# Transformer block: feed-forwards, gated recurrence with convolution, cross-attention, final norm

A Trainium2 kernel in raw Bass, and a series of changes to it. Each change is traced through the code, then its result is given.

Packed weight units pass through four slots: the sync queue loads `raw`, the scalar engine copies the float32r high part into `wh`, and the Pool engine writes the remainder into `wl`. TensorE multiplies split operands with three matmuls per product into four rotating PSUM banks. The vector engine, for some groups together with the scalar engine, empties each group, and `group_read`, which starts at 4, counts the groups read. The phases are a feed-forward, a mixing phase, cross-attention over a memory input, a second feed-forward and a final norm; their buffers overlay one another through `ExitStack` scopes that are closed and reused. Explicit semaphore counts order the engines, so each reuse of bytes has to be covered by a wait.

## The inputs

The reference program's inputs, by name, type and shape:

~~~text
x: float32 [1, 512, 1024]
mem: float32 [1, 256, 1024]
ffn1_norm: float32 [1, 1024]
ffn1_w_gu: float32 [1, 1024, 5632]
ffn1_w_down: float32 [1, 2816, 1024]
mix_norm: float32 [1, 1024]
w_in: float32 [1, 1024, 3584]
lb_logits: float32 [2, 512]
hg_norm: float32 [1, 128]
conv_w: float32 [1, 3, 512]
conv_norm: float32 [1, 512]
w_out: float32 [1, 1024, 1024]
xa_norm: float32 [1, 1024]
mem_norm: float32 [1, 1024]
xa_wq: float32 [1, 1024, 1024]
xa_wkv: float32 [1, 1024, 2048]
xa_wo: float32 [1, 1024, 1024]
ffn2_norm: float32 [1, 1024]
ffn2_w_gu: float32 [1, 1024, 5632]
ffn2_w_down: float32 [1, 2816, 1024]
final_norm: float32 [1024]
~~~

## The kernel

This version passes the check below. Parts that the changes do not touch are left out, as marked.

~~~python
import concourse.bass as bass
from concourse import mybir
from contextlib import ExitStack
D = 1024
T = 512
KC = D // 128
FF = 2816
FC = FF // 128
HEADS = 4
CC = 4
M = 256
XH = 4
CHUNK = 64
NCH = T // CHUNK
TT = T // 128
EPS = 1e-6
SLOTS = 4
UNIT = 1024
DOWN_SPLIT = [8, 8, 6]
LEVELS = [32, 16, 8, 4, 2, 1]
NL = len(LEVELS) + 1
U_FFN1 = 0
N_UP = 2 * FC
N_DOWN = KC * len(DOWN_SPLIT)
U_DOWN1 = U_FFN1 + N_UP
U_MIX = U_DOWN1 + N_DOWN
MIX_SLOTS = [("f", 0), ("q", 0), ("v", 0), ("v", 1), ("v", 2), ("v", 3),
             ("f", 1), ("q", 1), ("g", 0), ("B", 0), ("C", 0), ("u", 0),
             ("f", 2), ("q", 2), ("g", 1), ("B", 1), ("C", 1), ("u", 1),
             ("f", 3), ("q", 3), ("g", 2), ("B", 2), ("C", 2), ("u", 2), ("g", 3), ("B", 3), ("C", 3), ("u", 3)]
U_WOUT = U_MIX + len(MIX_SLOTS)
U_KT = U_WOUT + KC
XA_ORDER = [("q", 0), ("q", 1), ("vx", 0), ("S", 0), ("vx", 1), ("q", 2), ("T", 0), ("q", 3), ("O", 0),
            ("q", 4), ("S", 1), ("q", 5), ("q", 6), ("T", 1), ("S", 2), ("O", 1), ("q", 7), ("T", 2), ("S", 3), ("O", 2)]
XU = {}
_u = U_KT + KC
for _s in XA_ORDER:
    if _s[0] in ("q", "vx"):
        XU[_s] = _u
        _u += 4 if _s[0] == "vx" else 1
U_WO = _u
U_FFN2 = U_WO + KC
U_DOWN2 = U_FFN2 + N_UP
NU = U_DOWN2 + N_DOWN
PARAMS = {}
_at = 0
for _n, _w in (("ffn1", KC), ("mix", KC), ("xa", KC), ("ffn2", KC), ("final", KC), ("mem", KC),
               ("hgn", 1), ("convn", CC), ("convw", 3 * CC), ("lb", 2 * HEADS)):
    PARAMS[_n] = _at
    _at += _w
NPAR = _at
HEAD_START = [0, 6, 12, 18]
HEAD_STEPS = [("A", 0), ("L", 0), ("L", 1), ("L", 2), ("K", 0), ("Q", 0), ("S", 0), ("O", 0), ("N", 0)]
STEPS = [[(kind, h, a) for h in range(HEADS) for r, (kind, a) in enumerate(HEAD_STEPS) if HEAD_START[h] + r == at]
         for at in range(len(MIX_SLOTS))]
def block_kernel(nc, w_all, x_t, mem_t, params, consts_mask, ident_d, out):
    f32 = mybir.dt.float32
    f32r = mybir.dt.float32r
    u8 = mybir.dt.uint8
    ALU = mybir.AluOpType
    ACT = mybir.ActivationFunctionType
    AX = mybir.AxisListType
    MULT, ADD, SUB = ALU.mult, ALU.add, ALU.subtract
    ctx = ExitStack()
    with ctx:
        def sb(name, shape, dt=f32, where=ctx):
            return where.enter_context(nc.sbuf_tensor(name, shape, dt))
        def sem(name):
            return ctx.enter_context(nc.semaphore(name))
        raw = sb("raw", [128, SLOTS, UNIT])
        wh = sb("wh", [128, SLOTS, UNIT], f32r)
# ... lines 72 to 74 left out
        xl = sb("xl", [128, KC, T], f32r)
        rstd = sb("rstd", [128, T])
        acc = sb("acc", [128, T])
        sq = sb("sq", [128, 2, T])
        gbuf = sb("gbuf", [128, 2, T])
        ubuf = sb("ubuf", [128, 2, T])
        convV, lf = ubuf[:, 0, :], ubuf[:, 1, :]
        ones = sb("ones", [128, 128])
        ident = sb("ident", [128, 128])
# ... lines 84 to 87 left out
        eps, one = few[:, 0:1], few[:, 1:2]
        cols = sb("cols", [128, 2, TT])
        ffn_mem = ExitStack()
        hid_h = sb("hid_h", [128, FC * T], f32r, ffn_mem)
# ... lines 92 to 99 left out
        V = sb("V", [128, TT, 512], f32, mix_mem)
        b = sb("b", [128, T], f32, mix_mem)
        restart = sb("restart", [128, T], f32, mix_mem)
        X = sb("X", [128, 2, T], f32, mix_mem)
        attn = sb("attn", [128, TT, 128], f32, mix_mem)
        eb = sb("eb", [128, T], f32, mix_mem)
        kd = sb("kd", [128, T], f32, mix_mem)
        kdT = sb("kdT", [128, TT, 128], f32, mix_mem)
        S = sb("S", [128, NCH - 1, 128], f32, mix_mem)
        osq = sb("osq", [128, T], f32, mix_mem)
        onrm = sb("onrm", [128, T], f32, mix_mem)[:, :]
        convB = sb("convB", [128, T], f32, mix_mem)
        convC = sb("convC", [128, T], f32, mix_mem)
        convU = sb("convU", [128, 2 + T], f32, mix_mem)
        convO = sb("convO", [128, CC, T], f32, mix_mem)
        mix_mem.close()
        xa_mem = ExitStack()
        kTh = sb("kTh", [128, KC, M], f32r, xa_mem)
        kTl = sb("kTl", [128, KC, M], f32r, xa_mem)
        vxh = sb("vxh", [128, 2, D], f32r, xa_mem)
        vxl = sb("vxl", [128, 2, D], f32r, xa_mem)
        smax = sb("smax", [128, TT], f32, xa_mem)
        ssum = sb("ssum", [128, TT], f32, xa_mem)
        kv_mem = ExitStack()
        memf = sb("memf", [128, KC, M], f32, kv_mem)
        mh = sb("mh", [128, KC, M], f32r, kv_mem)
        ml = sb("ml", [128, KC, M], f32r, kv_mem)
        kv_mem.close()
        qhl = sb("qhl", [128, 2, 2, 2, T], f32r, xa_mem)
        pTh = sb("pTh", [128, 2, T], f32r, xa_mem)
        pTl = sb("pTl", [128, 2, T], f32r, xa_mem)
        P = ubuf[:, :, :].rearrange("p a t -> p (a t)").rearrange("p (t m) -> p t m", m=M)
        xa_mem.close()
        bank = [ctx.enter_context(nc.psum_tensor(f"bank{i}", [128, 512], f32)) for i in range(4)]
        score_bank = [ctx.enter_context(nc.psum_tensor(f"score{i}", [128, 512], f32)) for i in range(2)]
        o_bank = ctx.enter_context(nc.psum_tensor("o_bank", [128, 512], f32))
        n_bank = ctx.enter_context(nc.psum_tensor("n_bank", [128, 512], f32))
        raw_loaded = [sem(f"raw_loaded{i}") for i in range(SLOTS)]
        x_loaded = [sem(f"x_loaded{i}") for i in range(KC)]
        par_loaded = sem("par_loaded")
        mask_loaded = sem("mask_loaded")
        ident_loaded = sem("ident_loaded")
        mem_loaded = sem("mem_loaded")
        out_stored = sem("out_stored")
        hi_ready = sem("hi_ready")
        lo_ready = sem("lo_ready")
        unit_used = sem("unit_used")
# ... lines 147 to 151 left out
        acc_clear = sem("acc_clear")
        n_done = sem("n_done")
        rms_ready = sem("rms_ready")
        silu_ready = sem("silu_ready")
        hid_new = sem("hid_new")
        hid_hi = sem("hid_hi")
        hid_lo = sem("hid_lo")
        dve_step = sem("dve_step")
        consts_ready = sem("consts_ready")
        lb_diff = sem("lb_diff")
        lb_exp = sem("lb_exp")
        act_step = sem("act_step")
        lb_ready = sem("lb_ready")
        k_ready = sem("k_ready")
        act_out = sem("act_out")
        lf_ready = sem("lf_ready")
        diff_ready = sem("diff_ready")
        exp_ready = sem("exp_ready")
        score_in = sem("score_in")
        score_done = sem("score_done")
        score_read = sem("score_read")
        kd_ready = sem("kd_ready")
        qd_ready = sem("qd_ready")
        kdT_ready = sem("kdT_ready")
        S_ready = sem("S_ready")
        o_done = sem("o_done")
        o_read = sem("o_read")
        osq_ready = sem("osq_ready")
        cat_new = sem("cat_new")
        cat_hi = sem("cat_hi")
        cat_lo = sem("cat_lo")
# ... lines 183 to 188 left out
        kv_hi = sem("kv_hi")
        q_hi = sem("q_hi")
        q_lo = sem("q_lo")
        xs_done = sem("xs_done")
        xmax_ready = sem("xmax_ready")
        p_exp = sem("p_exp")
        p_ready = sem("p_ready")
        pt_hi = sem("pt_hi")
        pt_lo = sem("pt_lo")
        gain = {n: PARAMS[n] for n in ("ffn1", "mix", "xa", "ffn2", "final", "mem")}
        def pcol(name, i):
            return par[:, PARAMS[name] + i:PARAMS[name] + i + 1]
        DIFFS = len(LEVELS) + 1
        EXPS = DIFFS + 1
        FN = {s_: i for i, s_ in enumerate([s_ for s_ in MIX_SLOTS if s_[0] in "qfg"])}
        G_UP1 = 0
        G_DOWN1 = G_UP1 + N_UP
        G_MIX = G_DOWN1 + KC
        SLOT_GROUP, g = [], G_MIX
        for kind, i in MIX_SLOTS:
            if kind == "v":
                SLOT_GROUP.append(g - (i if i else 0))
                g += 4 if i == 0 else 0
                if i:
                    SLOT_GROUP[-1] = SLOT_GROUP[-2]
            else:
                SLOT_GROUP.append(g)
                g += 1
        G_V = SLOT_GROUP[MIX_SLOTS.index(("v", 0))]
        G_WOUT = g
        G_KT = G_WOUT + KC
        XG, g = {}, G_KT + KC
        for step in XA_ORDER:
            if step[0] in ("q", "vx"):
                XG[step] = g
                g += 2 if step[0] == "vx" else 1
        G_WO = g
        G_UP2 = G_WO + KC
        G_DOWN2 = G_UP2 + N_UP
        X_GROUP = [None, G_DOWN1, G_WOUT, G_WO, G_DOWN2]
        Q_X0, Q_X1, Q_CONV, Q_X2, Q_X3, Q_X4 = 0, 8, 16, 20, 28, 36
        n_uses = ["ffn1", "mix", "mixcol"]
        for steps_ in STEPS:
            n_uses += [(kind, h) for kind, h, _ in steps_ if kind in ("Q", "S", "N")]
        n_uses += ["conv", "mem", "xa"]
        n_uses += [(kind, i) for kind, i in XA_ORDER + [("T", 3), ("O", 3)] if kind in ("T", "O")]
        n_uses += ["ffn2", "final"]
        N = {n: i for i, n in enumerate(n_uses)}
        roots = [n for n in n_uses if isinstance(n, str) or n[0] == "N"]
        R = {n: i for i, n in enumerate(roots)}
        def score_no(h, a):
            return NL * h + a
        block = ctx.enter_context(nc.Block())
        @block.sync
        def _(sp):
            for u in range(SLOTS):
                sp.dma_start(raw[:, u, :], w_all[u, :, :]).then_inc(raw_loaded[u], 16)
                if u == 0:
                    sp.dma_start(par[:, :], params).then_inc(par_loaded, 16)
            with sp.Fori(1, NU // SLOTS) as i:
                for c in range(SLOTS):
                    sp.wait_ge(lo_ready, i * SLOTS + (c - SLOTS + 1))
                    sp.dma_start(raw[:, c, :], w_all[bass.ds(i * SLOTS + c, 1), :, :].rearrange("a p n -> p (a n)"))\
                      .then_inc(raw_loaded[c], 16)
            for m in range(KC):
                sp.wait_ge(cat_new, KC + m + 1)
                sp.dma_start(out[m, :, :], x[:, m, :]).then_inc(out_stored, 16)
            sp.wait_ge(out_stored, 16 * KC)
        @block.gpsimd
        def _(pool):
            with pool.Fori(0, NU // SLOTS) as i:
                for c in range(SLOTS):
                    pool.wait_ge(hi_ready, i * SLOTS + (c + 1))
                    nc.gpsimd.tensor_tensor(wl[:, c, :], raw[:, c, :], wh[:, c, :].bitcast(f32), SUB)\
                        .then_inc(lo_ready, 1)
        @block.scalar
        def _(act):
            def hi(u, slot=None, use=None):
                slot = u % SLOTS if slot is None else slot
                use = u // SLOTS if use is None else use
                act.wait_ge(raw_loaded[slot], (use + 1) * 16)
                if not (isinstance(u, int) and u < SLOTS):
                    act.wait_ge(unit_used, u + (1 - SLOTS))
                nc.scalar.activation(wh[:, slot, :], raw[:, slot, :], ACT.Copy).then_inc(hi_ready, 1)
            def ahead(u, i=None, base=0):
                if i is None:
                    if u + SLOTS < NU:
                        hi(u + SLOTS)
                else:
                    hi(i + (u + SLOTS), (u + SLOTS) % SLOTS, None)
            def ahead_loop(first, i4, c):
                u = first + c + SLOTS
                slot = u % SLOTS
                act.wait_ge(raw_loaded[slot], i4 * (16 // SLOTS) + 16 * (u // SLOTS + 1))
                act.wait_ge(unit_used, i4 + (u + 1 - SLOTS))
                nc.scalar.activation(wh[:, slot, :], raw[:, slot, :], ACT.Copy).then_inc(hi_ready, 1)
            def square(src, n, width=T):
                if n >= 2 if isinstance(n, int) else True:
                    act.wait_ge(sq_added, n - 1)
                slot = n % 2
                nc.scalar.activation(sq[:, slot, 0:width], src, ACT.Square).then_inc(sq_ready, 1)
            def new_x(phase, m, qn, split=True, i=None):
                off = 0 if i is None else i * 4
                chunk = m if i is None else None
                xs = x[:, m, :] if i is None else x[:, bass.ds(i * 4 + m, 1), :].rearrange("p a t -> p (a t)")
                if i is not None:
                    pass
                elif phase > 0:
                    act.wait_ge(group_read, X_GROUP[phase] + m + 5)
                else:
                    act.wait_ge(x_loaded[m], 16)
                if split:
                    name = ["ffn1", "mix", "xa", "ffn2"][phase]
                    if i is None:
                        dst, gcol = xh[:, m, :], pcol(name, m)
                    else:
                        dst = xh[:, bass.ds(i * 4 + m, 1), :].rearrange("p a t -> p (a t)")
                        gcol = par[:, bass.ds(i * 4 + (gain[name] + m), 1)]
                    nc.scalar.activation(dst, xs, ACT.Copy, scale=gcol).then_inc(x_hi, 1)
                if i is None and qn + m >= 2:
                    act.wait_ge(sq_added, qn + m - 1)
                nc.scalar.activation(sq[:, (qn + m) % 2, :], xs, ACT.Square).then_inc(sq_ready, 1)
            def root(name, dst, src, width):
                act.wait_ge(n_done, N[name] + 1)
                nc.scalar.activation(dst, src, ACT.Sqrt, bias=eps, scale=1.0 / width).then_inc(rms_ready, 1)
            def root_of(name, width=D, cols_=T):
                act.wait_ge(n_done, N[name] + 1)
                nc.scalar.activation(rstd[:, 0:cols_], n_bank[:, 0:cols_], ACT.Sqrt, bias=eps,
                                           scale=1.0 / width)\
                    .then_inc(rms_ready, 1)
            def ffn(first, last, norm, which):
                u0, g0, hb = (U_FFN1, G_UP1, 0) if which == 0 else (U_FFN2, G_UP2, FC)
                def up(i, j):
                    ahead_loop(u0, i * 4, 2 * j)
                    act.wait_ge(group_read, i * 4 + (g0 + 2 * j + 5))
                    nc.scalar.activation(gbuf[:, j, :], gbuf[:, j, :], ACT.Silu).then_inc(silu_ready, 1)
                    act.wait_ge(hid_new, i * 2 + (hb + j + 1))
                    ahead_loop(u0, i * 4, 2 * j + 1)
                    nc.scalar.activation(hid_h[:, bass.ds(i * (2 * T) + j * T, T)], ubuf[:, j, :], ACT.Copy)\
                        .then_inc(hid_hi, 1)
                act_first = True
                for j in range(2):
                    if j == 0:
                        ahead(u0)
                        root_of(norm)
                        act.wait_ge(group_read, g0 + 2 * j + 5)
                        nc.scalar.activation(gbuf[:, j, :], gbuf[:, j, :], ACT.Silu).then_inc(silu_ready, 1)
                        ahead(u0 + 1)
                    else:
                        ahead(u0 + 2)
                        act.wait_ge(group_read, g0 + 2 * j + 5)
                        nc.scalar.activation(gbuf[:, j, :], gbuf[:, j, :], ACT.Silu).then_inc(silu_ready, 1)
                        ahead(u0 + 3)
                    act.wait_ge(hid_new, hb + j + 1)
                    nc.scalar.activation(hid_h[:, j * T:(j + 1) * T], ubuf[:, j, :], ACT.Copy).then_inc(hid_hi, 1)
                with act.Fori(1, FC // 2) as i:
                    up(i, 0)
                    up(i, 1)
                ud = u0 + N_UP
                nd = len(DOWN_SPLIT)
                phase = 1 if which == 0 else 4
                qn = Q_X1 if which == 0 else Q_X4
                if which == 0:
                    with act.Fori(0, KC // 4) as i:
                        for m in range(4):
                            for c in range(nd):
                                if c == nd - 1:
                                    act.wait_ge(group_read, i * 4 + (X_GROUP[phase] + m + 5))
                                    act.wait_ge(sq_added, i * 4 + (qn + m - 1))
                                ahead_loop(ud, i * (4 * nd), m * nd + c)
                            new_x(phase, m, qn, True, i)
                else:
                    for m in range(KC):
                        for c in range(nd):
                            ahead(ud + m * nd + c)
                        new_x(phase, m, qn, False)
# ... lines 365 to 381 left out
            def link(ins):
                own[0] += 1
                ins.then_inc(act_step, 1)
                act.wait_ge(act_step, own[0])
            def inverse_root(name, dst, src, width):
                act.wait_ge(n_done, N[name] + 1)
                link(nc.scalar.activation(dst, src, ACT.Ln, bias=eps, scale=1.0 / width))
                nc.scalar.activation(dst, dst, ACT.Exp, scale=-0.5).then_inc(rms_ready, 1)
            def step(kind, h, a):
# ... lines 391 to 407 left out
                if kind == "N":
                    inverse_root(("N", h), osq[:, :], n_bank[:, :], 128)
                    act.wait_ge(cat_new, h + 1)
                    nc.scalar.activation(cat_h[:, h, :], onrm, ACT.Copy).then_inc(cat_hi, 1)
            for at, (kind, c) in enumerate(MIX_SLOTS):
                ahead(U_MIX + at)
                if at == 0:
                    root_of("mix")
                if at == 1:
                    act.wait_ge(n_done, N["mixcol"] + 1)
                    nc.scalar.activation(cols[:, 0, :], n_bank[:, 0:TT], ACT.Sqrt, bias=eps, scale=1.0 / D)\
                        .then_inc(rms_ready, 1)
                if kind in "qfg":
# ... lines 421 to 426 left out
                if kind == "u":
                    act.wait_ge(conv_new, c + 1)
                    square(convO[:, c, :], Q_CONV + c)
                for st in STEPS[at]:
                    step(*st)
            inverse_root("conv", osq[:, :], n_bank[:, :], 128 * CC)
            for c in range(CC):
                act.wait_ge(cat_new, HEADS + c + 1)
                nc.scalar.activation(cat_h[:, HEADS + c, :], convO[:, c, :], ACT.Copy).then_inc(cat_hi, 1)
            act.wait_ge(cat_lo, KC)
            act.dma_start(memf[:, :, :], mem_t).then_inc(mem_loaded, 16)
            for m in range(KC):
                ahead(U_WOUT + m)
                if m == 5:
                    inverse_root("mem", rstd[:, 0:M], n_bank[:, 0:M], D)
                    for k in range(KC):
                        act.wait_ge(mem_norm, k + 1)
                        nc.scalar.activation(mh[:, k, :], memf[:, k, :], ACT.Copy).then_inc(mem_hi, 1)
                new_x(2, m, Q_X2)
                if m == 3:
                    act.wait_ge(mem_loaded, 16)
                    for k in range(KC):
                        if k >= 2:
                            act.wait_ge(msq_added, k)
                        nc.scalar.activation(ubuf[:, k % 2, 0:M], memf[:, k, :], ACT.Square).then_inc(msq_ready, 1)
            for g in range(KC):
                ahead(U_KT + g)
                if g == 1:
                    root_of("xa")
                act.wait_ge(unit_used, U_KT + g + 1)
                nc.scalar.activation(kTh[:, g, :], bank[(G_KT + g) % 4][:, 0:M], ACT.Copy).then_inc(kv_hi, 1)
            for kind, i in XA_ORDER + [("T", 3), ("O", 3)]:
                if kind == "q":
                    ahead(XU["q", i])
                    act.wait_ge(group_read, XG["q", i] + 5)
                    nc.scalar.activation(qhl[:, (i // 2) % 2, 0, i % 2, :], gbuf[:, i % 2, :], ACT.Copy)\
                        .then_inc(q_hi, 1)
                if kind == "vx":
                    for c in range(4):
                        ahead(XU["vx", i] + c)
                    act.wait_ge(unit_used, XU["vx", i] + 4)
                    for t in range(2):
                        nc.scalar.activation(vxh[:, t, 512 * i:512 * i + 512], bank[(XG["vx", i] + t) % 4][:, :],
                                             ACT.Copy).then_inc(kv_hi, 1)
                if kind == "S":
                    act.wait_ge(xmax_ready, i + 1)
                    if i > 0:
                        act.wait_ge(n_done, N["T", i - 1] + 1)
                    for t in range(TT):
                        nc.scalar.activation(P[:, t, :], score_bank[t // 2][:, (t % 2) * M:(t % 2 + 1) * M], ACT.Exp,
                                             bias=smax[:, t:t + 1], scale=1.0 / 16, accum_out=ssum[:, t:t + 1])\
                            .then_inc(p_exp, 1)
                if kind == "T":
                    act.wait_ge(n_done, N["T", i] + 1)
                    for t, bk in enumerate((o_bank, n_bank)):
                        nc.scalar.activation(pTh[:, t, :], bk[:, :], ACT.Copy).then_inc(pt_hi, 1)
                if kind == "O":
                    act.wait_ge(n_done, N["O", i] + 1)
                    for d, bk in enumerate((o_bank, n_bank)):
                        nc.scalar.activation(cat_h[:, 2 * i + d, :], bk[:, :], ACT.Copy).then_inc(cat_hi, 1)
            for m in range(KC):
                ahead(U_WO + m)
                new_x(3, m, Q_X3)
            ffn(0, 0, "ffn2", 1)
            root_of("final")
        @block.vector
        def _(dve):
            steps = [0]
            def link(ins):
                steps[0] += 1
                ins.then_inc(dve_step, 1)
                dve.wait_ge(dve_step, steps[0])
                return ins
            V_ = nc.vector
            V_.memset(ones[:, :], 1.0).then_inc(consts_ready, 1)
            V_.memset(one, 1.0).then_inc(consts_ready, 1)
            V_.memset(eps, EPS).then_inc(consts_ready, 1)
            link(V_.memset(acc[:, :], 0.0))
            V_.memset(rstd[:, :], 0.0).then_inc(group_read, 4)
            dve.wait_ge(par_loaded, 16)
            l0 = par[:, PARAMS["lb"]:PARAMS["lb"] + HEADS]
# ... lines 508 to 511 left out
            def chunk_lo(phase, m, qn, i=None, split=True):
                off = 0 if i is None else i * 4
                if split:
                    name = ["ffn1", "mix", "xa", "ffn2"][phase]
                    if i is None:
                        xs, dh, dl, gcol = x[:, m, :], xh[:, m, :], xl[:, m, :], pcol(name, m)
# ... lines 518 to 524 left out
            def add_squares(n, off=0, width=T):
                dve.wait_ge(sq_ready, off + (n + 1))
                if n > 0:
                    dve.wait_ge(sq_added, off + n)
                V_.tensor_tensor(acc[:, 0:width], acc[:, 0:width], sq[:, n % 2, 0:width], ADD).then_inc(sq_added, 1)
            def clear_acc():
                V_.memset(acc[:, :], 0.0).then_inc(acc_clear, 1)
                link(V_.memset(eps, EPS)) if False else None
            def inverse(name, dst):
                dve.wait_ge(rms_ready, R[name] + 1)
                link(V_.reciprocal(dst, dst))
            def norm_of(name):
                inverse(name, rstd[:, :])
                if name != "mix":
                    clear()
            cleared = [0]
            def clear():
                cleared[0] += 1
                V_.memset(acc[:, :], 0.0).then_inc(acc_clear, 1)
                dve.wait_ge(acc_clear, cleared[0])
            def update_x(m, g, u, scale, i=None, nd=1):
                off = 0 if i is None else i * 4
                xs = x[:, m, :] if i is None else x[:, bass.ds(i * 4 + m, 1), :].rearrange("p a t -> p (a t)")
                dve.wait_ge(unit_used, (0 if i is None else i * (4 * nd)) + (u + nd * (m + 1)))
                V_.scalar_tensor_tensor(out=xs, in0=bank[(g + m) % 4][:, :], scalar=scale, in1=xs,
                                        op0=MULT, op1=ADD).then_inc(group_read, 1)
            def ffn(norm, which):
                u0, g0, hb = (U_FFN1, G_UP1, 0) if which == 0 else (U_FFN2, G_UP2, FC)
                def up(i, j, first=False):
                    gi = 0 if first else i * 4
                    ji = 0 if first else i * 2
                    ga, gu = g0 + 2 * j, g0 + 2 * j + 1
                    dve.wait_ge(unit_used, gi + (u0 + 2 * j + 1))
                    V_.tensor_tensor(gbuf[:, j, :], bank[ga % 4][:, :], rstd[:, :], MULT).then_inc(group_read, 1)
                    dve.wait_ge(unit_used, gi + (u0 + 2 * j + 2))
                    V_.tensor_tensor(ubuf[:, j, :], bank[gu % 4][:, :], rstd[:, :], MULT).then_inc(group_read, 1)
                    dve.wait_ge(group_read, gi + (gu + 1 + 4))
                    dve.wait_ge(silu_ready, ji + (hb + j + 1))
                    V_.tensor_tensor(ubuf[:, j, :], ubuf[:, j, :], gbuf[:, j, :], MULT).then_inc(hid_new, 1)
                    dve.wait_ge(hid_hi, ji + (hb + j + 1))
                    hs = slice(j * T, (j + 1) * T) if first else bass.ds(i * (2 * T) + j * T, T)
                    V_.tensor_tensor(hid_l[:, hs], ubuf[:, j, :], hid_h[:, hs].bitcast(f32), SUB).then_inc(hid_lo, 1)
                norm_of(norm)
                up(0, 0, True)
                up(0, 1, True)
                with dve.Fori(1, FC // 2) as i:
                    up(i, 0)
                    up(i, 1)
                gd = g0 + N_UP
                if which == 0:
                    with dve.Fori(0, KC // 4) as i:
                        for m in range(4):
                            update_x(m, gd, U_DOWN1, 0.5, i, len(DOWN_SPLIT))
                            chunk_lo(1, m, Q_X1, i)
                else:
                    for m in range(KC):
                        update_x(m, gd, U_DOWN2, 0.5, None, len(DOWN_SPLIT))
                        chunk_lo(4, m, Q_X4, None, False)
# ... lines 583 to 600 left out
            def blocks(t_, m):
                return t_.rearrange("p (n s m) -> p n s m", s=2, m=m)
# ... lines 603 to 680 left out
            for at, (kind, c) in enumerate(MIX_SLOTS):
                g = SLOT_GROUP[at]
                src = bank[g % 4][:, :]
                if kind in "qfg":
                    dst = {"q": qb, "f": fb, "g": gb}[kind][:, c % 2, :]
                    dve.wait_ge(unit_used, U_MIX + at + 1)
                    if kind == "q" and c >= 2:
                        dve.wait_ge(o_done, c - 1)
                    V_.tensor_tensor(dst, src, rstd[:, :], MULT).then_inc(group_read, 1)
                elif kind in "BC":
                    dst = convB if kind == "B" else convC
                    dve.wait_ge(unit_used, U_MIX + at + 1)
                    V_.tensor_tensor(dst[:, :], src, rstd[:, :], MULT).then_inc(group_read, 1)
                elif kind == "u":
                    dve.wait_ge(unit_used, U_MIX + at + 1)
                    V_.tensor_tensor(convU[:, 2:], src, rstd[:, :], MULT).then_inc(group_read, 1)
                    dve.wait_ge(group_read, g + 5)
                    link(V_.tensor_tensor(convU[:, 2:], convU[:, 2:], convC[:, :], MULT))
# ... lines 699 to 719 left out
            for c in range(CC):
# ... lines 721 to 723 left out
                V_.tensor_tensor(cat_l[:, HEADS + c, :], convO[:, c, :], cat_h[:, HEADS + c, :].bitcast(f32), SUB)\
                    .then_inc(cat_lo, 1)
            V_.memset(rstd[:, M:2 * M], 0.0).then_inc(msq_added, 1)
            for m in range(KC):
                if m == 5:
                    dve.wait_ge(rms_ready, R["mem"] + 1)
                    for k in range(KC):
                        V_.scalar_tensor_tensor(out=memf[:, k, :], in0=memf[:, k, :], scalar=pcol("mem", k),
                                                in1=rstd[:, 0:M], op0=MULT, op1=MULT).then_inc(mem_norm, 1)
                    for k in range(KC):
                        dve.wait_ge(mem_hi, k + 1)
# ... lines 735 to 738 left out
                if m == 3:
                    for k in range(KC):
                        dve.wait_ge(msq_ready, k + 1)
                        dve.wait_ge(msq_added, k + 1)
                        V_.tensor_tensor(rstd[:, M:2 * M], rstd[:, M:2 * M], ubuf[:, k % 2, 0:M], ADD)\
                            .then_inc(msq_added, 1)
            norm_of("xa")
            for g in range(KC):
                dve.wait_ge(kv_hi, g + 1)
                V_.tensor_tensor(kTl[:, g, :], bank[(G_KT + g) % 4][:, 0:M], kTh[:, g, :].bitcast(f32), SUB)\
                    .then_inc(group_read, 1)
            for kind, i in XA_ORDER + [("T", 3), ("O", 3)]:
                if kind == "q":
                    g = XG["q", i]
                    dve.wait_ge(unit_used, XU["q", i] + 1)
                    V_.tensor_tensor(gbuf[:, i % 2, :], bank[g % 4][:, :], rstd[:, :], MULT).then_inc(group_read, 1)
                    dve.wait_ge(q_hi, i + 1)
                    slot = (i // 2) % 2
                    V_.tensor_tensor(qhl[:, slot, 1, i % 2, :], gbuf[:, i % 2, :], qhl[:, slot, 0, i % 2, :].bitcast(f32),
                                     SUB).then_inc(q_lo, 1)
                if kind == "vx":
                    for t in range(2):
                        cs = slice(512 * i, 512 * i + 512)
                        dve.wait_ge(kv_hi, KC + 2 * i + t + 1)
                        V_.tensor_tensor(vxl[:, t, cs], bank[(XG["vx", i] + t) % 4][:, :],
                                         vxh[:, t, cs].bitcast(f32), SUB).then_inc(group_read, 1)
                if kind == "S":
                    dve.wait_ge(xs_done, i + 1)
                    for n in range(2):
                        link(V_.reduce_max(smax[:, 2 * n:2 * n + 2],
                                           score_bank[n][:, :].rearrange("p (t m) -> p t m", m=M), AX.X))
                    V_.tensor_scalar(smax[:, :], smax[:, :], -1.0 / 16, None, MULT).then_inc(xmax_ready, 1)
                    dve.wait_ge(p_exp, TT * (i + 1))
                    link(V_.reciprocal(ssum[:, :], ssum[:, :]))
                    V_.tensor_tensor(P[:, :, :], P[:, :, :],
                                     ssum[:, :].rearrange("p (t a) -> p t a", a=1).to_broadcast([128, TT, M]),
                                     MULT).then_inc(p_ready, 1)
                if kind == "T":
                    for t, bk in enumerate((o_bank, n_bank)):
                        dve.wait_ge(pt_hi, 2 * i + t + 1)
                        V_.tensor_tensor(pTl[:, t, :], bk[:, :], pTh[:, t, :].bitcast(f32), SUB)\
                            .then_inc(pt_lo, 1)
                if kind == "O":
                    for d, bk in enumerate((o_bank, n_bank)):
                        dve.wait_ge(cat_hi, KC + 2 * i + d + 1)
                        V_.tensor_tensor(cat_l[:, 2 * i + d, :], bk[:, :], cat_h[:, 2 * i + d, :].bitcast(f32), SUB)\
# ... lines 785 to 788 left out
            ffn("ffn2", 1)
            inverse("final", rstd[:, :])
            for m in range(KC):
                V_.scalar_tensor_tensor(out=x[:, m, :], in0=x[:, m, :], scalar=pcol("final", m), in1=rstd[:, :],
                                        op0=MULT, op1=MULT).then_inc(cat_new, 1)
        @block.tensor
        def _(pe):
            def product(out_, a, b_, first, last, skip=False):
                nc.tensor.matmul(out_, a[0], b_[0], start=first, stop=False)
                nc.tensor.matmul(out_, a[0], b_[1], start=False, stop=False)
                return nc.tensor.matmul(out_, a[1], b_[0], start=False, stop=last)
            def wpair(slot, lo, hi_):
                return wh[:, slot, lo:hi_], wl[:, slot, lo:hi_]
            def group(u, g, off_u=None, off_g=None, x_phase=None, src=(xh, xl), cols_=T, ready=None):
# ... lines 803 to 829 left out
            def sum_squares(name, added, width=T):
                pe.wait_ge(sq_added, added)
                n_wait(name)
                nc.tensor.matmul(n_bank[:, 0:width], ones[:, :], acc[:, 0:width], start=True, stop=True)\
                    .then_inc(n_done, 1)
            def ffn(which, norm, qn):
                u0, g0, hb = (U_FFN1, G_UP1, 0) if which == 0 else (U_FFN2, G_UP2, FC)
                ph = 0 if which == 0 else 3
                group(u0, g0, x_phase=ph)
                sum_squares(norm, qn + KC)
                for c in range(1, 4):
                    group(u0 + c, g0 + c)
                with pe.Fori(1, FC // 2) as i:
                    for c in range(4):
                        group(u0 + c, g0 + c, i * 4, i * 4)
                ud, gd, nd = u0 + N_UP, g0 + N_UP, len(DOWN_SPLIT)
                with pe.Fori(0, KC // 4) as i:
                    for m in range(4):
                        pe.wait_ge(group_read, i * 4 + (gd + m + 1))
                        j = 0
                        for c, n in enumerate(DOWN_SPLIT):
                            u = ud + m * nd + c
                            pe.wait_ge(lo_ready, i * (4 * nd) + (u + 1))
                            for k in range(n):
                                if m == 0:
                                    pe.wait_ge(hid_lo, hb + j + 1)
                                hs = slice(j * T, (j + 1) * T)
                                last = product(bank[(gd + m) % 4][:, :], wpair(u % SLOTS, 128 * k, 128 * k + 128),
                                               (hid_h[:, hs], hid_l[:, hs]), j == 0, j == FC - 1)
                                j += 1
                            last.then_inc(unit_used, 1)
            pe.wait_ge(consts_ready, 1)
            ffn(0, "ffn1", Q_X0)
            def step(kind, h, a):
# ... lines 864 to 888 left out
                if kind == "S":
                    pe.wait_ge(kdT_ready, h + 1)
                    pe.wait_ge(group_read, G_V + TT + 4)
                    n_wait(("S", h))
                    if h > 0:
# ... lines 894 to 914 left out
                if kind == "N":
                    pe.wait_ge(osq_ready, h + 1)
                    n_wait(("N", h))
                    nc.tensor.matmul(n_bank[:, :], ones[:, :], osq[:, :], start=True, stop=True).then_inc(n_done, 1)
            for at, (kind, c) in enumerate(MIX_SLOTS):
                u = U_MIX + at
# ... lines 921 to 958 left out
            for m in range(4, KC):
                group(U_WOUT + m, G_WOUT + m, src=(cat_h, cat_l))
                if m == 4:
                    pe.wait_ge(msq_added, KC + 1)
                    n_wait("mem")
                    nc.tensor.matmul(n_bank[:, 0:M], ones[:, :], rstd[:, M:2 * M], start=True, stop=True)\
                        .then_inc(n_done, 1)
            for g in range(KC):
                group(U_KT + g, G_KT + g, src=(mh, ml), cols_=M, ready=(mem_lo, 0) if g == 0 else None)
                if g == 1:
                    sum_squares("xa", Q_X2 + KC)
            def xa_step(kind, i):
                if kind == "q":
                    group(XU["q", i], XG["q", i], x_phase=2 if i == 0 else None)
                if kind == "vx":
                    for k2 in range(4):
                        u = XU["vx", i] + k2
                        pe.wait_ge(lo_ready, u + 1)
                        for t in range(2):
                            g = XG["vx", i] + t
                            if k2 == 0:
                                pe.wait_ge(group_read, g + 1)
                            for kk in range(2):
                                k = 2 * k2 + kk
                                ts = slice(128 * t, 128 * t + 128)
                                last = product(bank[g % 4][:, :], (mh[:, k, ts], ml[:, k, ts]),
                                               wpair(u % SLOTS, 512 * kk, 512 * kk + 512), k == 0, k == KC - 1)
                        last.then_inc(unit_used, 1)
                if kind == "S":
                    pe.wait_ge(q_lo, 2 * i + 2)
                    if i == 0:
                        pe.wait_ge(group_read, G_KT + KC + 4)
                    else:
                        pe.wait_ge(p_exp, TT * i)
                    for t in range(TT):
                        ts = slice(128 * t, 128 * t + 128)
                        for d in range(2):
                            last = product(score_bank[t // 2][:, (t % 2) * M:(t % 2 + 1) * M],
                                           (qhl[:, i % 2, 0, d, ts], qhl[:, i % 2, 1, d, ts]),
                                           (kTh[:, 2 * i + d, :], kTl[:, 2 * i + d, :]), d == 0, d == 1)
                    last.then_inc(xs_done, 1)
                if kind == "T":
                    pe.wait_ge(p_ready, i + 1)
                    n_wait(("T", i))
                    for t2, bk in enumerate((o_bank, n_bank)):
                        for t in range(TT):
                            last = nc.tensor.transpose(bk[:, 128 * t:128 * t + 128],
                                                       P[:, t, 128 * t2:128 * t2 + 128], ident[:, :])
                    last.then_inc(n_done, 1)
                if kind == "O":
                    n_wait(("O", i))
                    pe.wait_ge(group_read, XG["vx", i // 2] + 2 + 4)
                    for d, bk in enumerate((o_bank, n_bank)):
                        ds_ = slice(256 * i + 128 * d, 256 * i + 128 * d + 128)
                        for t in range(2):
                            last = product(bk[:, :], (vxh[:, t, ds_], vxl[:, t, ds_]),
                                           (pTh[:, t, :], pTl[:, t, :]), t == 0, t == 1)
                    last.then_inc(n_done, 1)
            for kind, i in XA_ORDER:
                xa_step(kind, i)
            together(U_WO, G_WO, {3: lambda: xa_step("T", 3), 5: lambda: xa_step("O", 3)}, KC)
            for m in range(4, KC):
                group(U_WO + m, G_WO + m, src=(cat_h, cat_l))
            ffn(1, "ffn2", Q_X3)
            sum_squares("final", Q_X4 + KC)
def _pack_weights(w):
    import numpy as np
    units = np.zeros((NU, 128, UNIT), np.float32)
    def k_major(mat):
        return mat.reshape(-1, 128, mat.shape[1]).transpose(1, 0, 2).reshape(128, -1)
    def cols128(mat, c):
        return k_major(mat[:, 128 * c:128 * c + 128])
# ... lines 1031 to 1058 left out
def _level_masks():
    import numpy as np
    s, t = np.arange(128)[:, None], np.arange(128)[None, :]
    masks = [(s // (2 * m) == t // (2 * m)) & (s % (2 * m) < m) & (t % (2 * m) >= m) for m in LEVELS]
    return np.stack(masks + [s == t], 1).reshape(128, -1).astype(np.float32)
def kernel(**inputs):
# ... lines 1065 to 1070 left out
    def column(v):
        return v.reshape(-1, 128).T
# ... lines 1073 to 1079 left out
    args = [nc.dram_tensor(n, a.shape, mybir.dt.from_np(a.dtype), kind="ExternalInput").ap() for n, a in arrays.items()]
    out = nc.dram_tensor("out_t", (KC, 128, T), mybir.dt.float32, kind="ExternalOutput").ap()
# ... lines 1082 to 1086 left out
~~~

## The check

Each version is built for the chip and then run in the instruction-level simulator with its race detector on. The run must end, and the outputs must be finite and agree with the reference within bounds. A version can fail by a data race (a PSUM bank conflict among them), a semaphore race, a deadlock, NaN or inf, wrong values, a read of memory that it has not written, or a refusal by the build. The simulator fills memory that was never written with NaN and refuses most reads of bytes that still belong to an earlier tile.

## Change 1, to the kernel above

~~~diff
--- before.py
+++ after.py
@@ -30,8 +30,9 @@
              ("f", 3), ("q", 3), ("g", 2), ("B", 2), ("C", 2), ("u", 2), ("g", 3), ("B", 3), ("C", 3), ("u", 3)]
 U_WOUT = U_MIX + len(MIX_SLOTS)
 U_KT = U_WOUT + KC
-XA_ORDER = [("q", 0), ("q", 1), ("vx", 0), ("S", 0), ("vx", 1), ("q", 2), ("T", 0), ("q", 3), ("O", 0),
-            ("q", 4), ("S", 1), ("q", 5), ("q", 6), ("T", 1), ("S", 2), ("O", 1), ("q", 7), ("T", 2), ("S", 3), ("O", 2)]
+XA_ORDER = [("q", 0), ("q", 1), ("q", 2), ("q", 3), ("S", 0), ("q", 4), ("q", 5), ("S", 1), ("T", 0),
+            ("vx", 0), ("O", 0), ("q", 6), ("q", 7), ("T", 1), ("S", 2), ("O", 1), ("vx", 1),
+            ("T", 2), ("S", 3), ("O", 2)]
 XU = {}
 _u = U_KT + KC
 for _s in XA_ORDER:
@@ -114,21 +115,22 @@
         convO = sb("convO", [128, CC, T], f32, mix_mem)
         mix_mem.close()
         xa_mem = ExitStack()
-        kTh = sb("kTh", [128, KC, M], f32r, xa_mem)
-        kTl = sb("kTl", [128, KC, M], f32r, xa_mem)
-        vxh = sb("vxh", [128, 2, D], f32r, xa_mem)
-        vxl = sb("vxl", [128, 2, D], f32r, xa_mem)
-        smax = sb("smax", [128, TT], f32, xa_mem)
-        ssum = sb("ssum", [128, TT], f32, xa_mem)
         kv_mem = ExitStack()
         memf = sb("memf", [128, KC, M], f32, kv_mem)
         mh = sb("mh", [128, KC, M], f32r, kv_mem)
         ml = sb("ml", [128, KC, M], f32r, kv_mem)
         kv_mem.close()
-        qhl = sb("qhl", [128, 2, 2, 2, T], f32r, xa_mem)
+        qh = sb("qh", [128, 2, 2, T], f32r, xa_mem)
+        ql = sb("ql", [128, 2, 2, T], f32r, xa_mem)
         pTh = sb("pTh", [128, 2, T], f32r, xa_mem)
         pTl = sb("pTl", [128, 2, T], f32r, xa_mem)
-        P = ubuf[:, :, :].rearrange("p a t -> p (a t)").rearrange("p (t m) -> p t m", m=M)
+        kTh = sb("kTh", [128, KC, M], f32r, xa_mem)
+        kTl = sb("kTl", [128, KC, M], f32r, xa_mem)
+        vxh = sb("vxh", [128, 2, D], f32r, xa_mem)
+        vxl = sb("vxl", [128, 2, D], f32r, xa_mem)
+        P = sb("P", [128, TT, M], f32, xa_mem)
+        smax = sb("smax", [128, TT], f32, xa_mem)
+        ssum = sb("ssum", [128, TT], f32, xa_mem)
         xa_mem.close()
         bank = [ctx.enter_context(nc.psum_tensor(f"bank{i}", [128, 512], f32)) for i in range(4)]
         score_bank = [ctx.enter_context(nc.psum_tensor(f"score{i}", [128, 512], f32)) for i in range(2)]
@@ -459,7 +461,7 @@
                 if kind == "q":
                     ahead(XU["q", i])
                     act.wait_ge(group_read, XG["q", i] + 5)
-                    nc.scalar.activation(qhl[:, (i // 2) % 2, 0, i % 2, :], gbuf[:, i % 2, :], ACT.Copy)\
+                    nc.scalar.activation(qh[:, (i // 2) % 2, i % 2, :], gbuf[:, i % 2, :], ACT.Copy)\
                         .then_inc(q_hi, 1)
                 if kind == "vx":
                     for c in range(4):
@@ -754,7 +756,7 @@
                     V_.tensor_tensor(gbuf[:, i % 2, :], bank[g % 4][:, :], rstd[:, :], MULT).then_inc(group_read, 1)
                     dve.wait_ge(q_hi, i + 1)
                     slot = (i // 2) % 2
-                    V_.tensor_tensor(qhl[:, slot, 1, i % 2, :], gbuf[:, i % 2, :], qhl[:, slot, 0, i % 2, :].bitcast(f32),
+                    V_.tensor_tensor(ql[:, slot, i % 2, :], gbuf[:, i % 2, :], qh[:, slot, i % 2, :].bitcast(f32),
                                      SUB).then_inc(q_lo, 1)
                 if kind == "vx":
                     for t in range(2):
@@ -994,7 +996,7 @@
                         ts = slice(128 * t, 128 * t + 128)
                         for d in range(2):
                             last = product(score_bank[t // 2][:, (t % 2) * M:(t % 2 + 1) * M],
-                                           (qhl[:, i % 2, 0, d, ts], qhl[:, i % 2, 1, d, ts]),
+                                           (qh[:, i % 2, d, ts], ql[:, i % 2, d, ts]),
                                            (kTh[:, 2 * i + d, :], kTl[:, 2 * i + d, :]), d == 0, d == 1)
                     last.then_inc(xs_done, 1)
                 if kind == "T":
~~~

The change reorders `XA_ORDER`, splits `qhl` into `qh` and `ql`, gives `P` its own buffer, and allocates `kTh`, `kTl`, `vxh` and `vxl` after `kv_mem` closes. Two things are to be checked: whether `mh` and `ml` stay intact under `ql`, `pTh` and `pTl` until the last `vx` product reads them, and whether every wait on `n_done`, `p_exp` and `p_ready` can be met in the new order.

`kv_mem` now opens first: `memf`, `mh` and `ml` take 8192 bytes per partition each, in that order. After `kv_mem.close()`, `qh` lies on `memf`, `ql` on `mh`, and `pTh` with `pTl` on `ml`. In the new order `q` 0 to `q` 5 are groups 96 to 101 and `vx` 0 takes 102 and 103.

Before `vx` 0 first reads `mh[:, 0, 0:128]`, TensorE has waited for `q_lo` 4 at `S` 1, `p_ready` 1 at `T` 0 and `group_read` 103. The vector engine handles `q` 4 after `S` 0: its read of group 100 is `group_read` 105, and its write of `ql[:, 0, 0, :]`, onto `mh` blocks 0 and 1, is `q_lo` 5. No wait covers that write, so it races with the read. The remainders of `q` 0 to 3 have also replaced `mh`, but `q_lo` 4 orders them, so they are lost data and no race. `T` 0 overlays `ml`, which a product of `vx` 0 reads only in its third matmul.

The waits can be met: TensorE's `S` 1 needs `p_exp` 4 and `T` 0 needs `p_ready` 1, both from `S` 0, and the exponentials of `S` 1 then get `n_done`.

Verdict: it fails with a data race.

Result: the version failed with a data race.

~~~text
RaceCondition: Single-core race (core 0)
READ(mh) without proper synchronization with prior op WRITE(ql) which is DVE instruction #469, but this READ is only synchronized with DVE instructions through #467.
Prior Instruction I-2105 : DVE TensorTensor wait:S[q_hi]>=5 out=[dt.float32r@ql_set:[[2048, 128], [1, 512]]] in=[dt.float32@gbuf_set:[[1024, 128], [1, 512]], dt.float32@qh_set:[[2048, 128], [1, 512]]] op=AluOpType.subtract  update:S[q_lo]++1
Current Instruction I-4673 :  PE Matmult wait:S[group_read]>=103 out=[dt.float32@bank2_set:[[512, 128], [1, 512]]] in=[dt.float32r@wh_set+2048:[[4096, 128], [1, 512]], dt.float32r@mh_set:[[2048, 128], [1, 128]]] start_tensor_calc=True stop_tensor_calc=False tile_size=(128, 128) tile_position=(0, 0) 
~~~

## Change 2, to the kernel above

~~~diff
--- before.py
+++ after.py
@@ -452,7 +452,7 @@
             for g in range(KC):
                 ahead(U_KT + g)
                 if g == 1:
-                    root_of("xa")
+                    inverse_root("xa", rstd[:, :], n_bank[:, :], D)
                 act.wait_ge(unit_used, U_KT + g + 1)
                 nc.scalar.activation(kTh[:, g, :], bank[(G_KT + g) % 4][:, 0:M], ACT.Copy).then_inc(kv_hi, 1)
             for kind, i in XA_ORDER + [("T", 3), ("O", 3)]:
@@ -488,7 +488,7 @@
                 ahead(U_WO + m)
                 new_x(3, m, Q_X3)
             ffn(0, 0, "ffn2", 1)
-            root_of("final")
+            inverse_root("final", rstd[:, :], n_bank[:, :], D)
         @block.vector
         def _(dve):
             steps = [0]
~~~

The change computes the `xa` and `final` roots on the scalar engine with `inverse_root`, an `Ln` followed by an `Exp`, in place of `root_of`. Two things are to be checked: whether `rstd` holds the reciprocal root once `norm_of("xa")` and `inverse("final", ...)` have run on the vector engine, and whether the counts on `act_step` and `rms_ready` still match their waits.

`inverse_root` writes `Ln` of `n_bank` with `bias=eps, scale=1.0 / width` into `rstd`, then `Exp` of that with `scale=-0.5`. The Trainium skill, page "ScalarE: Activation LUTs", gives an activation as func(scale * in + bias). With s the mean square plus `EPS`, `rstd` therefore holds s to the power -1/2, already the reciprocal root.

The vector engine's lines stay. `norm_of("xa")` calls `inverse`, which runs `V_.reciprocal(dst, dst)`, and `inverse("final", rstd[:, :])` does the same. The reciprocal turns s^(-1/2) into s^(1/2). For `mem`, which also uses `inverse_root`, the vector engine multiplies by `rstd` with no reciprocal.

Each `link` adds one to `own[0]` and one to `act_step` and waits for that count, so `Ln` ends before `Exp`. Only the `Exp` raises `rms_ready`, once per call. `R["xa"]` is 9 and `R["final"]` is 11, so the waits for 10 and 12 are met and the run ends. The queries in `gbuf` and the final `x` are multiplied by the root where division is due, each off by a factor s, so the output values are wrong.

Verdict: it gives wrong values.

Result: the version gave wrong values.

~~~text
output 0 (1, 512, 1024): relative error 6.872e+02 (under 2e-2 is asked for); farthest at (0, 456, 291): -10063.705078125 for -13.842679977416992
~~~

## Change 3, to the kernel above

~~~diff
--- before.py
+++ after.py
@@ -114,21 +114,22 @@
         convO = sb("convO", [128, CC, T], f32, mix_mem)
         mix_mem.close()
         xa_mem = ExitStack()
-        kTh = sb("kTh", [128, KC, M], f32r, xa_mem)
-        kTl = sb("kTl", [128, KC, M], f32r, xa_mem)
-        vxh = sb("vxh", [128, 2, D], f32r, xa_mem)
-        vxl = sb("vxl", [128, 2, D], f32r, xa_mem)
-        smax = sb("smax", [128, TT], f32, xa_mem)
-        ssum = sb("ssum", [128, TT], f32, xa_mem)
         kv_mem = ExitStack()
         memf = sb("memf", [128, KC, M], f32, kv_mem)
         mh = sb("mh", [128, KC, M], f32r, kv_mem)
         ml = sb("ml", [128, KC, M], f32r, kv_mem)
         kv_mem.close()
-        qhl = sb("qhl", [128, 2, 2, 2, T], f32r, xa_mem)
+        qh = sb("qh", [128, 2, 2, T], f32r, xa_mem)
+        ql = sb("ql", [128, 2, 2, T], f32r, xa_mem)
         pTh = sb("pTh", [128, 2, T], f32r, xa_mem)
         pTl = sb("pTl", [128, 2, T], f32r, xa_mem)
-        P = ubuf[:, :, :].rearrange("p a t -> p (a t)").rearrange("p (t m) -> p t m", m=M)
+        kTh = sb("kTh", [128, KC, M], f32r, xa_mem)
+        kTl = sb("kTl", [128, KC, M], f32r, xa_mem)
+        vxh = sb("vxh", [128, 2, D], f32r, xa_mem)
+        vxl = sb("vxl", [128, 2, D], f32r, xa_mem)
+        P = sb("P", [128, TT, M], f32, xa_mem)
+        smax = sb("smax", [128, TT], f32, xa_mem)
+        ssum = sb("ssum", [128, TT], f32, xa_mem)
         xa_mem.close()
         bank = [ctx.enter_context(nc.psum_tensor(f"bank{i}", [128, 512], f32)) for i in range(4)]
         score_bank = [ctx.enter_context(nc.psum_tensor(f"score{i}", [128, 512], f32)) for i in range(2)]
@@ -459,7 +460,7 @@
                 if kind == "q":
                     ahead(XU["q", i])
                     act.wait_ge(group_read, XG["q", i] + 5)
-                    nc.scalar.activation(qhl[:, (i // 2) % 2, 0, i % 2, :], gbuf[:, i % 2, :], ACT.Copy)\
+                    nc.scalar.activation(qh[:, (i // 2) % 2, i % 2, :], gbuf[:, i % 2, :], ACT.Copy)\
                         .then_inc(q_hi, 1)
                 if kind == "vx":
                     for c in range(4):
@@ -754,7 +755,7 @@
                     V_.tensor_tensor(gbuf[:, i % 2, :], bank[g % 4][:, :], rstd[:, :], MULT).then_inc(group_read, 1)
                     dve.wait_ge(q_hi, i + 1)
                     slot = (i // 2) % 2
-                    V_.tensor_tensor(qhl[:, slot, 1, i % 2, :], gbuf[:, i % 2, :], qhl[:, slot, 0, i % 2, :].bitcast(f32),
+                    V_.tensor_tensor(ql[:, slot, i % 2, :], gbuf[:, i % 2, :], qh[:, slot, i % 2, :].bitcast(f32),
                                      SUB).then_inc(q_lo, 1)
                 if kind == "vx":
                     for t in range(2):
@@ -994,7 +995,7 @@
                         ts = slice(128 * t, 128 * t + 128)
                         for d in range(2):
                             last = product(score_bank[t // 2][:, (t % 2) * M:(t % 2 + 1) * M],
-                                           (qhl[:, i % 2, 0, d, ts], qhl[:, i % 2, 1, d, ts]),
+                                           (qh[:, i % 2, d, ts], ql[:, i % 2, d, ts]),
                                            (kTh[:, 2 * i + d, :], kTl[:, 2 * i + d, :]), d == 0, d == 1)
                     last.then_inc(xs_done, 1)
                 if kind == "T":
~~~

The change splits `qhl` into `qh` and `ql`, gives `P` its own buffer instead of `ubuf`, and allocates `kTh`, `kTl`, `vxh` and `vxl` after `kv_mem` closes. Two things are to be checked: whether `mh` and `ml` stay intact under `ql`, `pTh` and `pTl` until the last `vx` product reads them, and whether `memf` is loaded only after the last access to the `mix_mem` buffers beneath it.

With `kv_mem` opened first, `memf`, `mh` and `ml` take 8192 bytes per partition each, and after the close `qh` lies on `memf`, `ql` on `mh`, `pTh` and `pTl` on `ml`. For `q` 0 the vector engine writes `ql[:, 0, 0, :]`, which is `mh` blocks 0 and 1, after `unit_used` for that unit and `q_hi` 1. It waits for nothing of `vx` 0.

TensorE goes from `q` 1, group 97, to `vx` 0, group 98, and waits there for its weights and `group_read` 99, the reads of groups 0 to 94. The read of `q` 0 is count 101. Nothing orders the write of `ql` against the read of `mh[:, 0, 0:128]`: a data race. `vx` 1 fares worse, since `S` 0 has awaited `q_lo` 2, but it comes later. `ml` stays intact: the scalar engine awaits all units of `vx` 1 before `T` 0.

The load of `memf` stands behind `act.wait_ge(cat_lo, KC)`. The convolution's `cat_l` subtractions raise that count and are the last vector reads of `convO`, and `inverse_root("conv", ...)` has already awaited TensorE's `conv` use, after every head's. That place holds.

Verdict: it fails with a data race.

Result: the version failed with a data race.

~~~text
RaceCondition: Single-core race (core 0)
WRITE(ql) without proper synchronization with prior op READ(mh) which is PE instruction #2902, but this WRITE is only synchronized with PE instructions through #2877.
Prior Instruction I-4507 :  PE Matmult wait:S[group_read]>=99 out=[dt.float32@bank2_set:[[512, 128], [1, 512]]] in=[dt.float32r@wh_set+2048:[[4096, 128], [1, 512]], dt.float32r@mh_set:[[2048, 128], [1, 128]]] start_tensor_calc=True stop_tensor_calc=False tile_size=(128, 128) tile_position=(0, 0) 
Current Instruction I-2079 : DVE TensorTensor wait:S[q_hi]>=1 out=[dt.float32r@ql_set:[[2048, 128], [1, 512]]] in=[dt.float32@gbuf_set:[[1024, 128], [1, 512]], dt.float32@qh_set:[[2048, 128], [1, 512]]] op=AluOpType.subtract  update:S[q_lo]++1
~~~
